# A change to a kernel

A Trainium2 kernel in raw Bass. Each change is traced through the code before it is run; then its result is given, and at the end why.

## The inputs

From the reference program:

~~~python
D_MODEL = 1024
BATCH = 1
SEQ = 256
DEPTH = 2
N_META = 16
LEAD = 128
PAD = LEAD - N_META
Q_BLOCK = 128
CHUNK = 64
EPS = 1e-6
NEG_INF = -1e30
MLA_HEADS = 8
MLA_Q_LORA = 256
MLA_KV_LORA = 128
MLA_NOPE = 64
MLA_ROPE = 32
MLA_V = 64
MLA_QK = MLA_NOPE + MLA_ROPE
MLA_VW = MLA_HEADS * MLA_V
ROPE_THETA = 10000.0
GLA_HEADS = 4
GLA_DK = 64
GLA_DV = 128
GLA_KW = GLA_HEADS * GLA_DK
GLA_VW = GLA_HEADS * GLA_DV
GLA_GATE_RANK = 16
GLA_GATE_NORM = 16.0
HGRN_HEADS = 4
HGRN_DK = 128
HGRN_DV = 128
HGRN_KW = HGRN_HEADS * HGRN_DK
HGRN_VW = HGRN_HEADS * HGRN_DV
N_BRANCH = 3
IN_SPLITS = (MLA_Q_LORA, MLA_KV_LORA, MLA_ROPE, GLA_KW, GLA_KW, GLA_VW, GLA_GATE_RANK, GLA_VW, HGRN_KW, HGRN_KW, HGRN_VW, HGRN_VW, N_BRANCH * D_MODEL)
IN_COLS = sum(IN_SPLITS)
D_FF = 2816
N_EXPERTS = 8
TOP_K = 2
D_EXPERT = 3584
MOE_BLOCK = 128
N_DENSE = (DEPTH + 1) // 2
N_MOE = DEPTH // 2
kernel_name = 'hybrid_mla_gla_hgrn2_moe_block'
~~~

The reference program's inputs, by name, type and shape:

~~~text
x: float32 [1, 256, 1024]
meta_tokens: float32 [16, 1024]
attn_norm: float32 [2, 1024]
w_in: float32 [2, 1024, 7088]
mla_cq_norm: float32 [2, 256]
w_mla_uq: float32 [2, 256, 768]
mla_ckv_norm: float32 [2, 128]
w_mla_ukv: float32 [2, 128, 1024]
mla_q_norm: float32 [2, 96]
mla_k_norm: float32 [2, 96]
w_gla_g2: float32 [2, 16, 256]
b_gla_g: float32 [2, 256]
gla_o_norm: float32 [2, 128]
hgrn_lower_bounds: float32 [2, 512]
hgrn_o_norm: float32 [2, 128]
w_mla_o: float32 [2, 512, 1024]
w_gla_o: float32 [2, 512, 1024]
w_hgrn_o: float32 [2, 512, 1024]
w_out: float32 [2, 1024, 1024]
ffn_norm: float32 [2, 1024]
w_ff_gate: float32 [1, 1024, 2816]
w_ff_up: float32 [1, 1024, 2816]
w_ff_down: float32 [1, 2816, 1024]
w_router: float32 [1, 1024, 8]
b_router: float32 [1, 8]
w_exp_gate: float32 [1, 8, 1024, 3584]
w_exp_up: float32 [1, 8, 1024, 3584]
w_exp_down: float32 [1, 8, 3584, 1024]
~~~

## The kernel

This version passes the check below. Parts that the changes do not touch are left out, as marked.

~~~python
from contextlib import ExitStack
import concourse.bass as bass
import numpy as np
from concourse import mybir
F32, F32R, I32 = mybir.dt.float32, mybir.dt.float32r, mybir.dt.int32
ALU = mybir.AluOpType
ACT = mybir.ActivationFunctionType
AX = mybir.AxisListType
P = 128
D = 1024
KD = D // P
META = 16
SEQ = 256
T = META + SEQ
DEPTH = 2
EPS = 1e-6
NEG = -1e30
GUARD = 40.0
HEADS, NOPE, ROPE, VDIM = 8, 64, 32, 64
QK = NOPE + ROPE
CH = 64
NCH = 5
LP = NCH * CH
OFF = CH - META
GLA_DK = 64
FF = 2816
NF = FF // P
NE = 8
DE = 3584
SWAP = np.roll(np.arange(ROPE), ROPE // 2)
COL = dict(dq=0, dkv=256, kr=384, gq=416, gk=672, gv=928, gd=1440, r=1456,
           hq=1968, hf=2480, hi=2992, hg=3504, gate=4016)
BLOCKS = ((0, META), (META, P), (META + P, P))
RAW, HI, LOOK, LOOK_LO = 6, 4, 3, 2
MRAW, MHI, MLOOK = 7, 6, 4
EC = 512
N_BL = DE // EC
GU = 4 * N_BL
N_DN = DE // P // 2
ITEM = GU + N_DN
GATHER_AT = 34
PCOL = {}
def param_columns():
    at = 0
    for name, n in (("attn", 8), ("ffn", 8), ("cq", 2), ("ckv", 1), ("qn", 1), ("kn", 1), ("bg", 2),
                    ("glao", 1), ("hgrno", 1), ("lb", 4)):
        PCOL[name] = at
        at += n
    return at
NPAR = param_columns()
def chunk_cols(c):
    if c == 0:
        return slice(OFF, CH), slice(0, META)
    return slice(c * CH, (c + 1) * CH), slice(META + (c - 1) * CH, META + c * CH)
def live(layer, kind):
    return slice(META if layer == DEPTH - 1 and kind in ("gate", "r", "hg", "wo", "wout") else 0, T)
def asks(layer):
    return META if layer == DEPTH - 1 else 0
def layer_jobs(layer):
    def run(kind, *which):
        return [(kind, i) for i in which]
# ... lines 62 to 71 left out
def ff_jobs(layer):
    jobs = []
    for f in range(NF):
        jobs += [("fg", f), ("fu", f)]
    jobs += [("fd", 3 * m + j) for m in range(8) for j in range(3)]
    return [(layer, k, i) for k, i in jobs]
def tile_shape(kind, i):
    if kind == "wo":
        return 4, 256
    if kind == "fd":
        return min(8, NF - 8 * (i % 3)), P
    return KD, P
# ... lines 84 to 89 left out
    elif kind in ("fg", "fu"):
# ... lines 91 to 104 left out
        elif kind in ("f", "q"):
# ... lines 106 to 110 left out
def mla_steps(layer):
    out = [("ss", 0), ("vm", 0)]
    for h in range(0, HEADS, 2):
        for s in ("qk", "nrm", "sc", "rc", "pt"):
            out += [(s, h), (s, h + 1)]
        out += [("pv", h + 1)]
    return [(layer, s, i) for s, i in out + [("ot", t) for t in range(4)]]
def la_steps(layer, unit):
    if unit == 0:
        at = [("gz", 0, 3), ("scan", 0, 5), ("mul1", 0, 10), ("mul2", 0, 12), ("mul3", 0, 14)]
        vt = 20
    else:
        at = [("pre", 0, 5), ("scan", 0, 6), ("mul1", 0, 9), ("mul2", 0, 11), ("mul3", 0, 12)]
# ... lines 124 to 133 left out
LATE = dict(ss=(0, 1), vm=(1, 0), qk=(0, 1), nrm=(0, 1), sc=(2, 1), rc=(1, 0), pt=(1, 1), pv=(0, 1),
            gz=(0, 1), scan=(1, 0), mul1=(0, 1), mul2=(1, 0), mul3=(0, 1), vt=(0, 0), kt=(0, 0), o=(0, 1), n=(0, 0))
def build_schedule():
    jobs = []
    side = {}
    for layer in range(DEPTH):
# ... lines 140 to 143 left out
        mla = mla_steps(layer)
        at = 2 * (g0 + kinds.index(("gd", 0))) + 2
        end = 2 * (g0 + kinds.index(("wo", 11))) + 1
        heads = [s for s in mla if s[1] != "ot"]
        for n, s in enumerate(heads):
            side.setdefault(at + n * (end - at) // len(heads), []).append(s)
        for s in mla[len(heads):]:
            side.setdefault(end + s[2] // 2, []).append(s)
        for unit, first in enumerate((("gd", 0), ("f", 0), ("f", 2))):
            for s, n in la_steps(layer, unit):
                side.setdefault(2 * (g0 + kinds.index(first)) + n, []).append(s)
        if layer % 2 == 0:
            jobs += ff_jobs(layer)
    order = [(slot, s) for slot in sorted(side) for s in side[slot]]
    shares = dict(pe={}, act={}, dve={})
    for slot, s in order:
        for engine, late in zip(shares, (0, *LATE.get(s[1], (0, 0)))):
            shares[engine].setdefault(slot + late, []).append(s)
    return jobs, shares
def bass_hybrid_trunk(nc, A, out):
    jobs, shares = build_schedule()
    NG = len(jobs)
    parts, outputs, of_job = 0, 0, []
    nexp, nsilu, ngate = 0, 0, 0
    for layer, kind, i in jobs:
# ... lines 169 to 177 left out
    def J(layer, kind, i):
        return of_job[place[(layer, kind, i)]]
    def takes(part, s):
        return s[1] in part and (s[1] != "kt" or part is PE_PART or (part is ACT_PART) == (s[0] % 3 == 1))
    PE_PART = {"ss", "vm", "qk", "nrm", "sc", "pt", "pv", "gz", "vt", "kt", "ds", "a", "o", "n"}
    ACT_PART = {"ss", "vm", "qk", "nrm", "sc", "rc", "pt", "ot", "gz", "pre", "scan", "mul1", "mul2", "vt", "kt",
                "o"}
    DVE_PART = {"ss", "qk", "nrm", "sc", "rc", "pt", "pv", "ot", "gz", "scan", "mul1", "mul2", "mul3", "kt",
                "ds", "a", "o", "n"}
    number = {}
    count = dict(mla=[0, 0, 0], la=[0, 0, 0])
    MLA_NAMES = {"ss", "vm", "qk", "nrm", "sc", "rc", "pt", "pv", "ot"}
    for e, (engine, have) in enumerate(zip(shares, (PE_PART, ACT_PART, DVE_PART))):
        for slot in sorted(shares[engine]):
            for s in shares[engine][slot]:
                c = count["mla" if s[1] in MLA_NAMES else "la"]
                c[e] += takes(have, s)
                number.setdefault(s, [0, 0, 0])[e] = c[e]
    def N(where, name, i, engine):
        return number[(where, name, i)][("pe", "act", "dve").index(engine)]
    ORDER = {1: 0, 2: 1, 0: 2}
    def mixed_by(layer, b, m):
        return 16 * layer + 8 * (ORDER[b] - 1) + m + 1
    def heads_of(unit):
        return 4 if unit % 3 == 0 else 2
    with ExitStack() as ctx:
        def sb(name, shape, dt=F32, c=ctx):
            return c.enter_context(nc.sbuf_tensor(name, shape, dt))
        def sem(name):
            return ctx.enter_context(nc.semaphore(name))
        bank = [ctx.enter_context(nc.psum_tensor(f"bank{i}", [P, 512], F32)) for i in range(8)]
# ... lines 209 to 211 left out
        C = sb("C", [P, A["consts"].shape[1]])
# ... lines 213 to 215 left out
        eps = sb("eps", [P, 1])
# ... lines 217 to 219 left out
        def gate_of(b, m):
            return (O[:, m // 4, m % 4, :], mixed[:, m, :], gt[:, m, :])[b]
        cc = {}
        at = 0
# ... lines 224 to 226 left out
        ident, ones = C[:, cc["ident"]], C[:, cc["ones"]]
# ... lines 228 to 234 left out
        UH = sb("UH", [P, KD, T], F32R, mix)
        UL = sb("UL", [P, KD, T], F32R, mix)
        ez = sb("ez", [P, 2, T], c=mix)
        tok = ExitStack()
        OH = sb("OH", [P, 4, T], F32R, tok)
        OL = sb("OL", [P, 4, T], F32R, tok)
        Q, K, G, B, X, QE, KE = (sb(n, [P, 2, LP], c=tok) for n in ("Q", "K", "G", "B", "X", "QE", "KE"))
# ... lines 242 to 244 left out
        VT = sb("VT", [P, 4, T], c=tok)
        V = sb("V", [P, 2, 512], c=tok)
        V0 = sb("V0", [META, 512], c=tok)
        KLT = sb("KLT", [P, 4, 256], c=tok)
        S = sb("S", [P, 4, 4, P], c=tok)
        AT = sb("AT", [P, 2, T], c=tok)
        AT_RT = sb("AT_RT", [P, 2, T], c=tok)
# ... lines 252 to 254 left out
        O = sb("O", [P, 2, 4, T], c=tok)
        dqT = sb("dqT", [P, 3, T], c=tok)
        rin = gt[:, 3:5, :]
        wuq = sb("wuq", [P, 2, HEADS * P], c=tok)
        wukv = sb("wukv", [P, HEADS * (NOPE + VDIM)], c=tok)
        vtok = sb("vtok", [P, 3, 512], c=tok)
        qk = sb("qk", [QK, 2, 2, T], c=tok)
        kr_keep = sb("kr_keep", [QK, T], c=tok)
        kr_sq = kr_keep[0:ROPE, :]
        qsq = sb("qsq", [P, 2, 2, T + 4], c=tok)
        k_gain = sb("k_gain", [P, DEPTH], c=tok)
        pr = sb("pr", [P, 2, 432], c=tok)
        mx = sb("mx", [P, 2, 3], c=tok)
        sm = sb("sm", [P, 2, 3], c=tok)
        ptf = sb("ptf", [P, 2, 384], c=tok)
        ptm = sb("ptm", [META, 2, T], c=tok)
        OT = sb("OT", [P, 4, T], c=tok)
        tok.close()
        dense = ExitStack()
        HH = sb("HH", [P, NF, T], F32R, dense)
        HL = sb("HL", [P, NF, T], F32R, dense)
        XH = sb("XH", [P, KD, T], F32R, dense)
        XL = sb("XL", [P, KD, T], F32R, dense)
# ... lines 278 to 296 left out
        MC = sb("MC", [P, P * 3])
        iota, tri, least = MC[:, 0:P], MC[:, P:2 * P], MC[:, 2 * P:2 * P + NE]
        rt = sb("rt", [P, 14, 2, NE])
        slot, top = sb("slot", [P, 2, 2]), sb("top", [P, 2, 4])
        row_r, slot_min = sb("row_r", [P, 2]), sb("slot_min", [P, 2])
        pair = sb("pair", [P, 2, 2, 2])
# ... lines 303 to 310 left out
        slots = nc.dram_tensor("slots", (13 * P, 2), F32, kind="Internal").ap()
        u_rows = nc.dram_tensor("u_rows", (3 * P, D), F32, kind="Internal").ap()
        y_rows = nc.dram_tensor("y_rows", (3 * P, D), F32, kind="Internal").ap()
# ... lines 314 to 329 left out
        kr_read, kr_made = sem("kr_read"), sem("kr_made")
        f_ready, lb_exp, lb_sub, lb_ready = sem("f_ready"), sem("lb_exp"), sem("lb_sub"), sem("lb_ready")
        mla_psum, mla_act, mla_dve = sem("mla_psum"), sem("mla_act"), sem("mla_dve")
        la_psum, la_act, la_dve = sem("la_psum"), sem("la_act"), sem("la_dve")
        act_step, dve_step = sem("act_step"), sem("dve_step")
# ... lines 335 to 353 left out
            def __init__(self, eng, s):
                self.eng, self.s, self.n = eng, s, 0
            def __call__(self, ins):
                ins.then_inc(self.s, 1)
                self.n += 1
            def wait(self):
                self.eng.wait_ge(self.s, self.n)
        def drained(eng, o):
            eng.wait_ge(bank_free[o % 2], o // 2 + 1)
        def tile_source(layer, kind, i):
            r, c = tile_shape(kind, i)
            return A["w_dense"][place[(layer, kind, i)], :, 0:r * c].rearrange("p (r c) -> p r c", r=r), (r, c)
        def expert_chunk(e, k):
            return A["w_exp"][bass.ds(e, 1), k, :, :].rearrange("o p c -> (o p) c")
# ... lines 368 to 373 left out
        for g, (_, kind, i) in enumerate(jobs):
# ... lines 375 to 379 left out
        def squares_of_act(phase, m):
            return KD * phase - KD // 2 + m + 1 if phase else m // 2 + 1
# ... lines 382 to 412 left out
            def load_chunk(e, k):
                sp.dma_start(mraw[k % MRAW][:], expert_chunk(e, k)).then_inc(mlanded[k % MRAW], 16)
# ... lines 415 to 479 left out
            def load_pairs(i):
                pool.dma_start(this_pair[:], slots[bass.ds(i * P, P), :]).then_inc(pairs_loaded, 16)
                pool.dma_start(next_pair[:], slots[bass.ds(i * P + P, P), :]).then_inc(pairs_loaded, 16)
                pool.wait_ge(pairs_loaded, i * 32 + 32)
                pool.sem_inc(this_made, 1)
            def next_rows(i):
                load_pairs(i)
                pool.wait_ge(x_gathered, i * 2 + 2)
                pool.sem_inc(row_step, 1)
                pool.indirect_dma_start(xtok[:], None, u_rows[:],
                                        bass.IndirectOffsetOnAxis(next_row[:, 0:1], 0)).then_inc(rows_landed, 16)
            def add_rows(i):
                pool.wait_ge(y_half_made, i * 2 + 4)
                pool.sem_inc(row_step, 1)
                pool.indirect_dma_start(y_rows[:], bass.IndirectOffsetOnAxis(this_row[:, 0:1], 0), ysb[:], None,
                                        compute_op=ALU.add).then_inc(y_added, 16)
                pool.wait_ge(y_added, i * 16 + 16)
                pool.sem_inc(rows_added, 1)
# ... lines 498 to 514 left out
        def _(act):
            st = Steps(act, act_step)
            A_ = nc.scalar.activation
            def split_hi(g):
                layer, kind, i = jobs[g]
                n = tile_source(layer, kind, i)[1]
                n = n[0] * n[1]
                act.wait_ge(landed[g % RAW], 16 * (g // RAW + 1))
                if g >= HI:
                    act.wait_ge(stream_done, of_job[g - HI]["part"] + of_job[g - HI]["parts"])
                A_(hi[g % HI][:, 0:n], raw[g % RAW][:, 0:n], ACT.Copy).then_inc(hi_made, 1)
            def square(phase, m):
                if phase == 0:
                    act.wait_ge(x_landed[m // 2], 16)
                else:
                    drained(act, norm_after[phase] + m)
                A_(gt[:, m, :], hT[:, m, :], ACT.Square).then_inc(norm_sq, 1)
            def raw_hi(m):
                drained(act, norm_after[1] + m)
                A_(XH[:, m, :], hT[:, m, :], ACT.Copy,
                   scale=par[:, 0, PCOL["ffn"] + m:PCOL["ffn"] + m + 1]).then_inc(x_hi, 1)
            def root(phase):
                act.wait_ge(norm_sum, phase + 1)
                st(A_(rr[:], bank[2][:, 0:T], ACT.Ln, bias=eps[:, 0:1], scale=1.0 / D))
                st.wait()
                A_(rr[:], rr[:], ACT.Exp, scale=-0.5).then_inc(norm_r, 1)
            def norm(phase):
                if phase:
                    square(phase, KD - 1)
                root(phase)
                for k in range(KD):
                    act.wait_ge(u_whole, KD * whole_before[phase] + k + 1)
                    A_(UH[:, k, :], mixed[:, k, :], ACT.Copy).then_inc(u_hi, 1)
            def sigmoid(x, ps, made, read):
                A_(x, ps, ACT.Relu, bias=guard[:, 0:1]).then_inc(read[0], 1)
                act.wait_ge(*read)
                st(A_(x, x, ACT.Exp, bias=guard[:, 0:1], scale=-1.0))
                st.wait()
                st(A_(x, x, ACT.Ln, bias=1.0))
                st.wait()
                A_(x, x, ACT.Exp, scale=-1.0).then_inc(made, 1)
            def evacuate(g):
                layer, kind, i = jobs[g]
# ... lines 558 to 565 left out
                if kind in ("dq", "dkv"):
                    t = i if kind == "dq" else 2
                    st(A_(dqT[:, t, :], ps, ACT.Copy))
                    A_(gt[:, t, :], ps, ACT.Square).then_inc(free, 1)
                elif kind == "gq":
                    A_(Q[:, i, OFF:LP], ps, ACT.Copy, scale=GLA_DK ** -0.5).then_inc(free, 1)
                elif kind == "gd":
                    st(A_(gdT[:], ps[0:16], ACT.Copy))
                    if layer:
                        act.wait_ge(mla_dve, N(layer - 1, "qk", HEADS - 1, "dve"))
                    A_(kr_sq, ps[NOPE:QK], ACT.Square).then_inc(kr_read, 1)
                elif kind == "v":
                    A_(VT[:, i if i < 4 else (i - 4) % 2, :], ps, ACT.Copy).then_inc(free, 1)
                elif kind == "f":
                    sigmoid(X[:, i % 2, OFF:LP], ps, f_sig, (free, o // 2 + 1))
                elif kind == "fg":
# ... lines 582 to 588 left out
                elif kind == "gate":
# ... lines 590 to 592 left out
                    elif b == 2 and m < 5:
                        act.wait_ge(mla_dve, N(layer, "ss", 0, "dve"))
                    sigmoid(gate_of(b, m)[:, c], ps, gate_made, (free, o // 2 + 1))
            def mixture_hi(g):
                layer, kind, i = jobs[g]
                if kind == "wo" and ORDER[i // 4] == 2:
                    for m in (2 * i, 2 * i + 1):
                        act.wait_ge(mix_done, mixed_by(layer, 0, m))
                        c = live(layer, kind)
                        A_(UH[:, m, c], mixed[:, m, c], ACT.Copy).then_inc(mixed_hi, 1)
            def mla(layer, name, i):
                p = i % 2
                Ma, Mb = bank[2 + 2 * p], bank[3 + 2 * p]
                if name in PE_PART:
                    act.wait_ge(mla_psum, N(layer, name, i, "pe"))
                if name == "ss":
                    st(A_(rin[:, 0, :], bank[2][:, 0:T], ACT.Ln, bias=eps[:, 0:1], scale=1.0 / 256))
                    st(A_(rin[:, 1, :], bank[3][:, 0:T], ACT.Ln, bias=eps[:, 0:1], scale=1.0 / 128))
                    st.wait()
                    A_(rin, rin, ACT.Exp, scale=-0.5).then_inc(mla_act, 1)
                elif name == "vm":
                    st(A_(vtok[0:META, 0, :], bank[4][0:META, :], ACT.Copy))
                    st(A_(vtok[:, 1, :], bank[5][:], ACT.Copy))
                    A_(vtok[:, 2, :], bank[2][:], ACT.Copy).then_inc(mla_act, 1)
                elif name == "qk":
                    if i >= 2:
                        act.wait_ge(mla_psum, N(layer, "sc", i - 2, "pe"))
                    st(A_(qk[0:NOPE, p, 0, :], Ma[0:NOPE, 0:T], ACT.Copy))
                    A_(qsq[0:QK, p, 0, 0:T], Ma[0:QK, 0:T], ACT.Square).then_inc(mla_act, 1)
                elif name == "nrm":
                    n = T + 2 + (asks(layer) == 0)
                    r = qsq[:, p, 1, 0:n]
                    st(A_(r, Mb[:, 0:n], ACT.Ln, bias=eps[:, 0:1], scale=1.0 / QK))
                    st.wait()
                    A_(r, r, ACT.Exp, scale=-0.5).then_inc(mla_act, 1)
                elif name == "sc":
                    act.wait_ge(mla_dve, N(layer, "sc", i, "dve"))
                    st(A_(pr[:, p, 0:272], pr[:, p, 0:272], ACT.Exp, bias=mx[:, p, 0:1], accum_out=sm[:, p, 0:1]))
                    ins = A_(pr[:, p, 272:416], pr[:, p, 272:416], ACT.Exp, bias=mx[:, p, 1:2],
                             accum_out=sm[:, p, 1:2])
                    if asks(layer) == 0:
                        st(ins)
                        ins = A_(pr[0:META, p, 416:432], pr[0:META, p, 416:432], ACT.Exp, bias=mx[0:META, p, 2:3],
                                 accum_out=sm[0:META, p, 2:3])
                    ins.then_inc(mla_act, 1)
                elif name == "rc":
                    act.wait_ge(mla_dve, N(layer, name, i, "dve"))
                    st(A_(pr[:, p, 0:272], pr[:, p, 0:272], ACT.Copy, scale=sm[:, p, 0:1]))
                    ins = A_(pr[:, p, 272:416], pr[:, p, 272:416], ACT.Copy, scale=sm[:, p, 1:2])
                    if asks(layer) == 0:
                        st(ins)
                        ins = A_(pr[0:META, p, 416:432], pr[0:META, p, 416:432], ACT.Copy, scale=sm[0:META, p, 2:3])
                    ins.then_inc(mla_act, 1)
                elif name == "pt":
                    A_(ptf[:, p, :], Mb[:, 0:384], ACT.Copy).then_inc(mla_act, 1)
                elif name == "ot":
                    act.wait_ge(mla_dve, N(layer, "pv", 2 * i + 1, "dve"))
                    act.wait_ge(stream_done, J(layer, "wo", 11)["part"] + 2)
                    A_(OH[:, i, asks(layer):], OT[:, i, asks(layer):], ACT.Copy).then_inc(mla_act, 1)
            def la(unit, name, i):
                scale = 1.0 / 16 if unit % 3 == 0 else 1.0
                layer = unit // 3
                L = bank[6 + i % 2]
# ... lines 656 to 702 left out
            def expert_hi(k, landings):
                act.wait_ge(mlanded[k % MRAW], landings)
                A_(mhi[k % MHI][:], mraw[k % MRAW][:], ACT.Copy).then_inc(mhi_made, 1)
# ... lines 706 to 749 left out
            def gathered_hi(first):
                for half in range(2):
                    act.wait_ge(x_gathered, first + half)
                    A_(xh[:, 4 * half:4 * half + 4, :].rearrange("p k s -> p (k s)"), bank[4 + half][:],
                       ACT.Copy).then_inc(xh_made, 1)
# ... lines 755 to 795 left out
        def _(dve):
            st = Steps(dve, dve_step)
            E = nc.vector
            TT, TS, STT, CP = E.tensor_tensor, E.tensor_scalar, E.scalar_tensor_tensor, E.tensor_copy
            def split_lo(g):
                layer, kind, i = jobs[g]
                n = tile_source(layer, kind, i)[1]
                n = n[0] * n[1]
                dve.wait_ge(hi_made, g + 1)
                TT(lo[g % RAW][:, 0:n], raw[g % RAW][:, 0:n], hi[g % HI][:, 0:n].bitcast(F32),
                   ALU.subtract).then_inc(lo_made, 1)
            def norm(phase, gain):
                dve.wait_ge(norm_r, phase + 1)
                for k in range(KD + 2):
                    if k < KD:
                        STT(mixed[:, k, :], hT[:, k, :], gain[:, k:k + 1], rr[:], ALU.mult, ALU.mult).then_inc(u_whole, 1)
                    if k >= 2:
                        m = k - 2
                        dve.wait_ge(u_hi, KD * whole_before[phase] + m + 1)
                        TT(UL[:, m, :], mixed[:, m, :], UH[:, m, :].bitcast(F32), ALU.subtract).then_inc(u_ready, 1)
            def polish(roots):
                for r, a, x, n in roots:
                    st(STT(a, r, -0.5 / n, r, ALU.mult, ALU.mult))
                st.wait()
                for r, a, x, n in roots:
                    st(STT(a, x, EPS * n, a, ALU.add, ALU.mult))
                st.wait()
                for r, a, x, n in roots:
                    st(STT(r, a, 1.5, r, ALU.add, ALU.mult))
                st.wait()
            def zero_pads():
                for t in (Q, K, G):
                    st(E.memset(t[:, :, 0:OFF], 0.0))
                st(E.memset(AT[:], 0.0))
                st(E.memset(KLT[:], 0.0))
                st(E.memset(rl[:], 0.0))
            def evacuate(g):
# ... lines 833 to 840 left out
                if kind == "gk":
                    dve.wait_ge(stream_done, j["part"] + 1)
                    CP(K[:, i, OFF:LP], ps).then_inc(free, 1)
                elif kind == "gd":
                    for n, t in ((0, "qn"), (1, "kn")):
                        g_ = par[NOPE:P, layer, PCOL[t]:PCOL[t] + 1]
                        if n == 0:
                            st(TS(turn[:, n, :], C[NOPE:P, cc["cos"]], g_, None, ALU.mult))
                        else:
                            st(TS(turn[:, n, :], C[NOPE:P, cc["cos"]], g_, QK ** -0.5, ALU.mult, ALU.mult))
                    st(STT(k_gain[0:NOPE, layer:layer + 1], par[0:NOPE, layer, PCOL["qn"]:PCOL["qn"] + 1], QK ** -0.5,
                           par[0:NOPE, layer, PCOL["kn"]:PCOL["kn"] + 1], ALU.mult, ALU.mult))
                    st.wait()
                    dve.wait_ge(kr_read, layer + 1)
                    st(TT(kr_keep[NOPE:QK, :], ps[NOPE:QK], AT_RT[NOPE:QK, 1, :], ALU.mult))
                    TT(ptf[NOPE:QK, 0, 0:T], ps[QK:P], AT_RT[QK:P, 1, :], ALU.mult).then_inc(free, 1)
                    drained(dve, o)
                    st.wait()
                    st(TT(kr_keep[NOPE:QK, :], kr_keep[NOPE:QK, :], ptf[NOPE:QK, 0, 0:T], ALU.add))
                    st.wait()
                elif kind == "q":
                    dve.wait_ge(logit_read, j["exp"] + 1)
                    CP(Q[:, i % 2, OFF:LP], ps).then_inc(free, 1)
                elif kind in ("r", "hg"):
                    dve.wait_ge(logit_read, j["exp"] + 1)
                    x = O[:, 0 if kind == "r" else 1, i, c]
# ... lines 867 to 882 left out
                elif kind in ("wout", "fd"):
# ... lines 884 to 886 left out
                    if kind == "wout" and layer == DEPTH - 1:
                        drained(dve, o)
                        TS(mixed[:, m, c], hT[:, m, c], gains[-1][:, m:m + 1], None, ALU.mult).then_inc(u_whole, 1)
                elif kind == "fg":
                    dve.wait_ge(stream_done, j["part"] + 1)
# ... lines 892 to 905 left out
            def raw_lo(m):
                dve.wait_ge(x_hi, m + 1)
                STT(XL[:, m, :], hT[:, m, :], par[:, 0, PCOL["ffn"] + m:PCOL["ffn"] + m + 1],
                    XH[:, m, :].bitcast(F32), ALU.mult, ALU.subtract).then_inc(x_ready, 1)
            def finish(g):
# ... lines 911 to 924 left out
                if kind == "f":
# ... lines 926 to 931 left out
                    st.wait()
                    TS(K[:, t, OFF:LP], x, -1.0, 1.0, ALU.mult, ALU.add).then_inc(f_ready, 1)
                elif kind == "q":
                    dve.wait_ge(exp_made, j["exp"] + 1)
# ... lines 936 to 949 left out
            def mla(layer, name, i):
# ... lines 951 to 953 left out
                if name == "ss":
                    dve.wait_ge(mla_act, N(layer, name, i, "act"))
                    for t in range(3):
                        g = par[:, layer, PCOL["cq"] + t:PCOL["cq"] + t + 1] if t < 2 else gain("ckv")
                        ins = STT(dqT[:, t, :], dqT[:, t, :], g, rin[:, t // 2, :], ALU.mult, ALU.mult)
                        if t < 2:
                            st(ins)
                        else:
                            ins.then_inc(mla_dve, 1)
                elif name == "qk":
                    dve.wait_ge(mla_psum, N(layer, name, i - p, "pe"))
                    if i >= 2:
                        dve.wait_ge(mla_psum, N(layer, "sc", i - 2, "pe"))
                    st(CP(qk[0:NOPE, p, 1, :], bank[5][NOPE * p:NOPE * p + NOPE, 0:T]))
                    st(CP(qsq[NOPE:QK, p, 1, 0:T], kr_sq))
                    st.wait()
                    st(TT(qsq[0:NOPE, p, 1, 0:T], qk[0:NOPE, p, 1, :], qk[0:NOPE, p, 1, :], ALU.mult))
                    dve.wait_ge(mla_act, N(layer, name, i, "act"))
                    st(TT(qk[NOPE:QK, p, 0, :], Ma[NOPE:QK, 0:T], AT_RT[NOPE:QK, 0, :], ALU.mult))
                    st(TT(ptf[NOPE:QK, p, 0:T], Ma[QK:P, 0:T], AT_RT[QK:P, 0, :], ALU.mult))
                    st.wait()
                    TT(qk[NOPE:QK, p, 0, :], qk[NOPE:QK, p, 0, :], ptf[NOPE:QK, p, 0:T], ALU.add).then_inc(mla_dve, 1)
                elif name == "nrm":
                    dve.wait_ge(mla_act, N(layer, name, i, "act"))
                    n = T + 2 + (asks(layer) == 0)
                    polish([(qsq[:, p, 1, 0:n], ptf[:, p, 0:n], Mb[:, 0:n], QK)])
                    st(STT(qk[0:NOPE, p, 1, :], qk[0:NOPE, p, 1, :], k_gain[0:NOPE, layer:layer + 1],
                           qsq[0:NOPE, p, 1, 0:T], ALU.mult, ALU.mult))
                    TT(qk[NOPE:QK, p, 1, :], kr_keep[NOPE:QK, :], qsq[NOPE:QK, p, 1, 0:T],
                       ALU.mult).then_inc(mla_dve, 1)
                elif name == "sc":
                    dve.wait_ge(mla_psum, N(layer, name, i, "pe"))
                    mask = C[:, cc["smask"]]
                    for b, (rows, c0, c1) in enumerate(((P, 0, 272), (P, 272, 416), (META, 416, 432))[:2 + (asks(layer) == 0)]):
                        q_r = qsq[0:rows, p, 1, T + b:T + b + 1]
                        st(STT(pr[0:rows, p, c0:c1], Ma[0:rows, c0:c1], q_r, mask[0:rows, c0:c1], ALU.mult, ALU.add))
                    st.wait()
                    st(E.tensor_reduce(mx[:, p, 0:1], pr[:, p, 0:272], AX.X, ALU.max, negate=True))
                    ins = E.tensor_reduce(mx[:, p, 1:2], pr[:, p, 272:416], AX.X, ALU.max, negate=True)
                    if asks(layer) == 0:
                        st(ins)
                        ins = E.tensor_reduce(mx[0:META, p, 2:3], pr[0:META, p, 416:432], AX.X, ALU.max, negate=True)
                    ins.then_inc(mla_dve, 1)
                elif name == "rc":
                    dve.wait_ge(mla_act, N(layer, "sc", i, "act"))
                    ins = E.reciprocal(sm[:, p, 0:2], sm[:, p, 0:2])
                    if asks(layer) == 0:
                        st(ins)
                        ins = E.reciprocal(sm[0:META, p, 2:3], sm[0:META, p, 2:3])
                    ins.then_inc(mla_dve, 1)
                elif name == "pt":
                    dve.wait_ge(mla_psum, N(layer, name, i, "pe"))
                    CP(ptm[:, p, asks(layer):], Ma[0:META, asks(layer):T]).then_inc(mla_dve, 1)
                elif name == "pv":
                    dve.wait_ge(mla_psum, N(layer, name, i, "pe"))
                    CP(OT[:, i // 2, asks(layer):], bank[2][:, asks(layer):T]).then_inc(mla_dve, 1)
                elif name == "ot":
                    dve.wait_ge(mla_act, N(layer, name, i, "act"))
                    c = slice(asks(layer), T)
                    TT(OL[:, i, c], OT[:, i, c], OH[:, i, c].bitcast(F32), ALU.subtract).then_inc(mla_dve, 1)
            def la(unit, name, i):
                layer, u = divmod(unit, 3)
                L = bank[6 + i % 2]
# ... lines 1017 to 1031 left out
                        st(E.tensor_tensor_scan(B[:, t, :], C[:, cc["reset"]], G[:, t, :], 0.0, ALU.mult, ALU.add))
# ... lines 1033 to 1140 left out
            def expert_lo(k, made):
                dve.wait_ge(mhi_made, made)
                TT(mlo[k % MRAW][:], mraw[k % MRAW][:], mhi[k % MHI][:].bitcast(F32),
                   ALU.subtract).then_inc(mlo_made, 1)
# ... lines 1145 to 1171 left out
            R = lambda n: rt[:, n, :, :]
# ... lines 1173 to 1176 left out
            def pick_first(which, values, eq, sel):
                st(E.tensor_reduce(top[:, :, which:which + 1], values, AX.X, ALU.max))
                st.wait()
                st(TT(eq, values, top[:, :, which:which + 1].broadcast_to([P, 2, NE]), ALU.is_equal))
                st.wait()
                for b in range(2):
                    st(E.tensor_tensor_scan(tmp[:, b, :], eq[:, b, :], eq[:, b, :], 0.0, ALU.add, ALU.bypass))
                st.wait()
                st(STT(sel, tmp, 1.0, eq, ALU.is_equal, ALU.mult))
                st.wait()
# ... lines 1187 to 1218 left out
            def gathered_lo(first):
                for half in range(2):
                    dve.wait_ge(xh_made, first + half)
                    TT(xl[:, 4 * half:4 * half + 4, :].rearrange("p k s -> p (k s)"), bank[4 + half][:],
                       xh[:, 4 * half:4 * half + 4, :].rearrange("p k s -> p (k s)").bitcast(F32),
                       ALU.subtract).then_inc(xl_made, 1)
# ... lines 1225 to 1275 left out
        def _(pe):
            MM, TR = pe.matmul, pe.transpose
            def norm(phase):
                for k in range(1, KD, 2) if phase == 0 else (KD - 2, KD - 1):
                    ins = sum_squares(phase, k)
                ins.then_inc(norm_sum, 1)
            def sum_squares(phase, m):
                if phase and m < KD - 1:
                    pe.wait_ge(sq_added, (KD - 2) * phase)
                    return MM(bank[2][:, 0:T], ones, gt[:, 0, :], start=True, stop=False)
                if phase == 0:
                    pe.wait_ge(pair_added, m // 2 + 1)
                else:
                    pe.wait_ge(norm_sq, squares_of_act(phase, m))
                return MM(bank[2][:, 0:T], ones, gt[:, m, :], start=phase == 0 and m == 1, stop=m == KD - 1)
            def product(ps, g, k, row, xh_, xl_, first, last, c0=0):
                h, l = hi[g % HI][:, c0:c0 + P], lo[g % RAW][:, c0:c0 + P]
                MM(ps, h, xh_, start=first, stop=False)
                MM(ps, h, xl_, start=False, stop=False)
                return MM(ps, l, xh_, start=False, stop=last)
# ... lines 1296 to 1339 left out
            def mla(layer, name, i):
                p = i % 2
                Ma, Mb = bank[2 + 2 * p], bank[3 + 2 * p]
                if name == "ss":
# ... lines 1344 to 1346 left out
                    MM(bank[2][:, 0:T], ones, gt[:, 1, :], start=False, stop=True)
                    MM(bank[3][:, 0:T], ones, gt[:, 2, :], start=True, stop=True).then_inc(mla_psum, 1)
                elif name == "vm":
                    pe.wait_ge(mla_dve, N(layer, "ss", 0, "dve"))
                    pe.wait_ge(small_landed, 48 * (layer + 1))
                    for b, (c0, n) in enumerate(BLOCKS):
                        ins = MM(bank[(4, 5, 2)[b]][0:n, :],
                                 dqT[:, 2, c0:c0 + n], wukv[:, HEADS * NOPE:], start=True, stop=True)
                    ins.then_inc(mla_psum, 1)
                elif name == "qk":
                    if i < 2:
                        pe.wait_ge(mla_act, N(layer, "vm", 0, "act"))
                    else:
                        pe.wait_ge(mla_dve, N(layer, "pv", i - p - 1, "dve"))
                    for t in range(2):
                        ins = MM(Ma[:, 0:T], wuq[:, t, i * P:(i + 1) * P], dqT[:, t, :], start=t == 0, stop=t == 1)
                    if p == 0:
                        ins = MM(bank[5][:, 0:T], wukv[:, i * NOPE:(i + 2) * NOPE], dqT[:, 2, :], start=True, stop=True)
                    ins.then_inc(mla_psum, 1)
                elif name == "nrm":
                    pe.wait_ge(mla_act, N(layer, "qk", i, "act"))
                    pe.wait_ge(mla_dve, N(layer, "qk", i, "dve"))
                    for b, c0 in enumerate((META + P, META) if asks(layer) else (META + P, META, 0)):
                        MM(Mb[:, T + b:T + b + 1], qsq[0:QK, p, 0, c0:c0 + P], ones[0:QK, 0:1], start=True, stop=True)
                    MM(Mb[:, 0:T], ones[0:QK, :], qsq[0:QK, p, 1, 0:T], start=True, stop=True).then_inc(mla_psum, 1)
                elif name == "sc":
                    pe.wait_ge(mla_dve, N(layer, "nrm", i, "dve"))
                    q_, k_ = qk[:, p, 0, :], qk[:, p, 1, :]
                    MM(Ma[:, 0:272], q_[:, 144:272], k_, start=True, stop=True)
                    ins = MM(Ma[:, 272:416], q_[:, 16:144], k_[:, 0:144], start=True, stop=True)
                    if asks(layer) == 0:
                        ins = MM(Ma[0:META, 416:432], q_[:, 0:16], k_[:, 0:16], start=True, stop=True)
                    ins.then_inc(mla_psum, 1)
                elif name == "pt":
                    pe.wait_ge(mla_act, N(layer, "rc", i, "act"))
                    TR(Mb[:, 0:128], pr[:, p, 288:416], ident)
                    TR(Mb[:, 128:256], pr[:, p, 16:144], ident)
# ... lines 1384 to 1386 left out
                    if asks(layer) == 0:
                        ins = TR(Ma[0:META, 0:16], pr[0:META, p, 416:432], ident[0:META, 0:META])
                    ins.then_inc(mla_psum, 1)
                elif name == "pv":
                    pe.wait_ge(mla_act, N(layer, "pt", i, "act"))
                    pe.wait_ge(mla_dve, N(layer, "pt", i, "dve"))
                    for b, (lo_, n, keys) in enumerate(((asks(layer), META, ptm), (META, P, ptf), (META + P, P, ptf))):
                        for q in range(2):
                            c = slice((i - 1 + q) * VDIM, (i + q) * VDIM)
                            w_ = (slice(asks(layer), T), slice(0, 256), slice(256, 384))[b]
                            ins = MM(bank[2][VDIM * q:VDIM * q + VDIM, lo_:T], vtok[0:n, b, c], keys[0:n, q, w_],
                                     start=b == 0, stop=b == 2)
                    ins.then_inc(mla_psum, 1)
            def la(unit, name, i):
                layer, u = divmod(unit, 3)
                L = bank[6 + i % 2]
# ... lines 1403 to 1481 left out
            def keep_busy(n):
                for _ in range(n):
                    MM(bank[3][:, 0:T], ez[:, 0, 0:P], ez[:, 0, :], start=True, stop=True)
# ... lines 1485 to 1490 left out
            def logits(k):
                pe.wait_ge(u_whole, KD * whole_before[len(norm_before) + 1] + k + 1)
                for b in range(2):
                    ins = MM(bank[4 + b][:, 0:NE], mixed[:, k, META + b * P:META + (b + 1) * P], wr[:, k, :],
                             start=k == 0, stop=k == KD - 1)
                return ins
# ... lines 1497 to 1526 left out
            def turn_tokens(src, first, b, done):
                for half in range(2):
                    for k in range(4):
                        ins = TR(bank[first + half][:, k * P:(k + 1) * P],
                                 src[:, 4 * half + k, META + b * P:META + (b + 1) * P], ident)
                    ins.then_inc(done, 1)
# ... lines 1533 to 1547 left out
            def gather():
                for half in range(2):
                    for k in range(4):
                        for b in range(2):
                            c0 = (4 * half + k) * P
                            ins = MM(bank[4 + half][:, k * P:(k + 1) * P], utok[:, b, c0:c0 + P], sel[:, b, :],
                                     start=b == 0, stop=b == 1)
                    ins.then_inc(x_gathered, 1)
            def turn_rows():
                for half in range(2):
                    for k in range(4):
                        c0 = (4 * half + k) * P
                        ins = TR(bank[4 + half][:, k * P:(k + 1) * P], xtok[:, c0:c0 + P], ident)
                    ins.then_inc(x_gathered, 1)
# ... lines 1562 to 1611 left out
                            ins = TR(bank[6][:, f * P:(f + 1) * P], hs[:, f * P:(f + 1) * P], ident)
                        ins.then_inc(h_turned, 1)
                    if k == GATHER_AT:
                        pe.wait_ge(rows_landed, i * 16 + 16)
                        turn_rows()
CONSTS = [("ident", P), ("ones", P), ("cos", T), ("smask", 432), ("cmask", P),
          ("reset", LP)]
def constants():
    c = {n: np.zeros((P, w), np.float32) for n, w in CONSTS}
    p = np.arange(P)
    c["ident"][p, p] = 1
    c["ones"][:] = 1
    half = ROPE // 2
    inv = np.float32(10000.0) ** (-np.arange(half, dtype=np.float32) / np.float32(half))
    ang = np.arange(T, dtype=np.float32)[None, :] * inv[:, None].astype(np.float32)
    c["cos"][NOPE:QK] = np.concatenate([np.cos(ang)] * 2)
    c["cos"][QK:P] = np.concatenate([-np.sin(ang), np.sin(ang)])
    for c0, q0, n in ((0, META + P, T), (T, META, META + P), (T + META + P, 0, META)):
        c["smask"][:, c0:c0 + n] = np.where(np.arange(n)[None, :] <= q0 + p[:, None], 0, NEG)
    j, i = np.arange(CH)[:, None], np.arange(CH)[None, :]
    c["cmask"][0:CH, 0:CH] = j <= i
    c["cmask"][CH:P, CH:P] = j <= i
    c["reset"][:] = (np.arange(LP) % CH != 0)[None, :]
    out = np.concatenate([c[n] for n, _ in CONSTS], 1).astype(np.float32)
    moe = np.concatenate([np.tile(np.arange(P)[None, :], (P, 1)), p[:, None] < p[None, :],
                          np.zeros((P, P))], 1).astype(np.float32)
    moe[:, 2 * P] = -1
    return out, moe
WEIGHTS = ["w_gla_g2", "w_router", "b_router"]
def expert_chunks(a):
    gu = [np.asarray(a[n])[0].reshape(NE, 2, 4, P, N_BL, EC).transpose(0, 4, 1, 3, 2, 5)
          for n in ("w_exp_gate", "w_exp_up")]
    gu = np.stack(gu, 2).reshape(NE, GU, P, 2048)
    dn = np.asarray(a["w_exp_down"])[0].reshape(NE, N_DN, 2, P, D).transpose(0, 1, 3, 2, 4).reshape(NE, N_DN, P, 2048)
    return np.ascontiguousarray(np.concatenate([gu, dn], 1))
def lay_out(a):
    ins = {n: np.ascontiguousarray(a[n]) for n in WEIGHTS + []}
# ... lines 1649 to 1655 left out
        for layer in range(DEPTH):
# ... lines 1657 to 1669 left out
    for g, (layer, kind, i) in enumerate(jobs):
# ... lines 1671 to 1681 left out
def kernel(**inputs):
    import concourse.bacc as _bacc
    from concourse.bass_utils import run_bass_kernel_spmd as _run
    nc = _bacc.Bacc("TRN2", target_bir_lowering=False, num_devices=1)
    arrays = {f"in_{n}": a for n, a in lay_out(inputs).items()}
    A = {n[3:]: nc.dram_tensor(n, a.shape, mybir.dt.from_np(a.dtype), kind="ExternalInput").ap()
         for n, a in arrays.items()}
    out = nc.dram_tensor("out", (1, SEQ, D), F32, kind="ExternalOutput").ap()
    bass_hybrid_trunk(nc, A, out)
    return _run(nc, [arrays], core_ids=[0]).results[0]["out"]
~~~

## The check

Each version is built for the chip and then run in the instruction-level simulator with its race detector on. The run must end, and the outputs must be finite and agree with the reference within bounds. A version can fail by a data race, a semaphore race, a deadlock, NaN or inf, wrong values, a read of memory that it has not written, or a refusal by the build. The simulator fills memory that was never written with NaN and refuses most reads of bytes that still belong to an earlier tile.

## Change 1, to the kernel above

~~~diff
--- before.py
+++ after.py
@@ -147,6 +147,10 @@
         heads = [s for s in mla if s[1] != "ot"]
         for n, s in enumerate(heads):
             side.setdefault(at + n * (end - at) // len(heads), []).append(s)
+        for n, (_, s, i) in enumerate(heads):
+            if s == "nrm" and i % 2 == 0:
+                slot = at + n * (end - at) // len(heads)
+                side[slot].insert(side[slot].index((layer, s, i)) + 1, (layer, "ks", i))
         for s in mla[len(heads):]:
             side.setdefault(end + s[2] // 2, []).append(s)
         for unit, first in enumerate((("gd", 0), ("f", 0), ("f", 2))):
@@ -182,11 +186,11 @@
     PE_PART = {"ss", "vm", "qk", "nrm", "sc", "pt", "pv", "gz", "vt", "kt", "ds", "a", "o", "n"}
     ACT_PART = {"ss", "vm", "qk", "nrm", "sc", "rc", "pt", "ot", "gz", "pre", "scan", "mul1", "mul2", "vt", "kt",
                 "o"}
-    DVE_PART = {"ss", "qk", "nrm", "sc", "rc", "pt", "pv", "ot", "gz", "scan", "mul1", "mul2", "mul3", "kt",
+    DVE_PART = {"ss", "qk", "ks", "nrm", "sc", "rc", "pt", "pv", "ot", "gz", "scan", "mul1", "mul2", "mul3", "kt",
                 "ds", "a", "o", "n"}
     number = {}
     count = dict(mla=[0, 0, 0], la=[0, 0, 0])
-    MLA_NAMES = {"ss", "vm", "qk", "nrm", "sc", "rc", "pt", "pv", "ot"}
+    MLA_NAMES = {"ss", "vm", "qk", "ks", "nrm", "sc", "rc", "pt", "pv", "ot"}
     for e, (engine, have) in enumerate(zip(shares, (PE_PART, ACT_PART, DVE_PART))):
         for slot in sorted(shares[engine]):
             for s in shares[engine][slot]:
@@ -261,12 +265,14 @@
         qk = sb("qk", [QK, 2, 2, T], c=tok)
         kr_keep = sb("kr_keep", [QK, T], c=tok)
         kr_sq = kr_keep[0:ROPE, :]
-        qsq = sb("qsq", [P, 2, 2, T + 4], c=tok)
         k_gain = sb("k_gain", [P, DEPTH], c=tok)
+        odd_r = sb("odd_r", [P, 2, 4], c=tok)
         pr = sb("pr", [P, 2, 432], c=tok)
         mx = sb("mx", [P, 2, 3], c=tok)
         sm = sb("sm", [P, 2, 3], c=tok)
         ptf = sb("ptf", [P, 2, 384], c=tok)
+        qsq = sb("qsq", [P, 2, 2, T + 4], c=tok)
+        k_sum, rope_sum, pair_r = qsq[:, 0, 1, :], qsq[:, 1, 1, :], ptf[:, 0, 0:T + 4]
         ptm = sb("ptm", [META, 2, T], c=tok)
         OT = sb("OT", [P, 4, T], c=tok)
         tok.close()
@@ -571,8 +577,6 @@
                     A_(Q[:, i, OFF:LP], ps, ACT.Copy, scale=GLA_DK ** -0.5).then_inc(free, 1)
                 elif kind == "gd":
                     st(A_(gdT[:], ps[0:16], ACT.Copy))
-                    if layer:
-                        act.wait_ge(mla_dve, N(layer - 1, "qk", HEADS - 1, "dve"))
                     A_(kr_sq, ps[NOPE:QK], ACT.Square).then_inc(kr_read, 1)
                 elif kind == "v":
                     A_(VT[:, i if i < 4 else (i - 4) % 2, :], ps, ACT.Copy).then_inc(free, 1)
@@ -613,16 +617,25 @@
                 elif name == "vm":
                     st(A_(vtok[0:META, 0, :], bank[4][0:META, :], ACT.Copy))
                     st(A_(vtok[:, 1, :], bank[5][:], ACT.Copy))
+                    st(A_(rope_sum[:, 0:T], bank[3][:, 0:T], ACT.Copy))
                     A_(vtok[:, 2, :], bank[2][:], ACT.Copy).then_inc(mla_act, 1)
                 elif name == "qk":
                     if i >= 2:
                         act.wait_ge(mla_psum, N(layer, "sc", i - 2, "pe"))
                     st(A_(qk[0:NOPE, p, 0, :], Ma[0:NOPE, 0:T], ACT.Copy))
-                    A_(qsq[0:QK, p, 0, 0:T], Ma[0:QK, 0:T], ACT.Square).then_inc(mla_act, 1)
+                    ins = A_(qsq[0:QK, p, 0, 0:T], Ma[0:QK, 0:T], ACT.Square)
+                    if p == 0:
+                        st(ins)
+                        ins = A_(k_sum[:, 0:T], bank[5][:, 0:T], ACT.Square)
+                    ins.then_inc(mla_act, 1)
                 elif name == "nrm":
-                    n = T + 2 + (asks(layer) == 0)
-                    r = qsq[:, p, 1, 0:n]
-                    st(A_(r, Mb[:, 0:n], ACT.Ln, bias=eps[:, 0:1], scale=1.0 / QK))
+                    n = 2 + (asks(layer) == 0)
+                    if p == 0:
+                        act.wait_ge(mla_dve, N(layer, "ks", i, "dve"))
+                        x, r = k_sum[:, 0:T + n], pair_r[:, 0:T + n]
+                    else:
+                        x, r = Mb[:, T:T + n], odd_r[:, 0, 0:n]
+                    st(A_(r, x, ACT.Ln, bias=eps[:, 0:1], scale=1.0 / QK))
                     st.wait()
                     A_(r, r, ACT.Exp, scale=-0.5).then_inc(mla_act, 1)
                 elif name == "sc":
@@ -850,13 +863,17 @@
                             st(TS(turn[:, n, :], C[NOPE:P, cc["cos"]], g_, QK ** -0.5, ALU.mult, ALU.mult))
                     st(STT(k_gain[0:NOPE, layer:layer + 1], par[0:NOPE, layer, PCOL["qn"]:PCOL["qn"] + 1], QK ** -0.5,
                            par[0:NOPE, layer, PCOL["kn"]:PCOL["kn"] + 1], ALU.mult, ALU.mult))
+                    st(E.memset(rope_sum[:, T:T + 4], 0.0))
                     st.wait()
                     dve.wait_ge(kr_read, layer + 1)
                     st(TT(kr_keep[NOPE:QK, :], ps[NOPE:QK], AT_RT[NOPE:QK, 1, :], ALU.mult))
                     TT(ptf[NOPE:QK, 0, 0:T], ps[QK:P], AT_RT[QK:P, 1, :], ALU.mult).then_inc(free, 1)
                     drained(dve, o)
                     st.wait()
+                    st(CP(k_gain[NOPE:P, layer:layer + 1], k_gain[0:NOPE, layer:layer + 1]))
                     st(TT(kr_keep[NOPE:QK, :], kr_keep[NOPE:QK, :], ptf[NOPE:QK, 0, 0:T], ALU.add))
+                    st.wait()
+                    st(CP(kr_keep[ROPE:NOPE, :], kr_keep[NOPE:QK, :]))
                     st.wait()
                 elif kind == "q":
                     dve.wait_ge(logit_read, j["exp"] + 1)
@@ -961,31 +978,42 @@
                         else:
                             ins.then_inc(mla_dve, 1)
                 elif name == "qk":
-                    dve.wait_ge(mla_psum, N(layer, name, i - p, "pe"))
                     if i >= 2:
                         dve.wait_ge(mla_psum, N(layer, "sc", i - 2, "pe"))
-                    st(CP(qk[0:NOPE, p, 1, :], bank[5][NOPE * p:NOPE * p + NOPE, 0:T]))
-                    st(CP(qsq[NOPE:QK, p, 1, 0:T], kr_sq))
-                    st.wait()
-                    st(TT(qsq[0:NOPE, p, 1, 0:T], qk[0:NOPE, p, 1, :], qk[0:NOPE, p, 1, :], ALU.mult))
                     dve.wait_ge(mla_act, N(layer, name, i, "act"))
                     st(TT(qk[NOPE:QK, p, 0, :], Ma[NOPE:QK, 0:T], AT_RT[NOPE:QK, 0, :], ALU.mult))
                     st(TT(ptf[NOPE:QK, p, 0:T], Ma[QK:P, 0:T], AT_RT[QK:P, 0, :], ALU.mult))
                     st.wait()
                     TT(qk[NOPE:QK, p, 0, :], qk[NOPE:QK, p, 0, :], ptf[NOPE:QK, p, 0:T], ALU.add).then_inc(mla_dve, 1)
+                elif name == "ks":
+                    n = T + 2 + (asks(layer) == 0)
+                    dve.wait_ge(mla_psum, N(layer, "nrm", i, "pe"))
+                    TT(k_sum[:, 0:n], Mb[:, 0:n], rope_sum[:, 0:n], ALU.add).then_inc(mla_dve, 1)
                 elif name == "nrm":
                     dve.wait_ge(mla_act, N(layer, name, i, "act"))
-                    n = T + 2 + (asks(layer) == 0)
-                    polish([(qsq[:, p, 1, 0:n], ptf[:, p, 0:n], Mb[:, 0:n], QK)])
-                    st(STT(qk[0:NOPE, p, 1, :], qk[0:NOPE, p, 1, :], k_gain[0:NOPE, layer:layer + 1],
-                           qsq[0:NOPE, p, 1, 0:T], ALU.mult, ALU.mult))
-                    TT(qk[NOPE:QK, p, 1, :], kr_keep[NOPE:QK, :], qsq[NOPE:QK, p, 1, 0:T],
-                       ALU.mult).then_inc(mla_dve, 1)
+                    n = 2 + (asks(layer) == 0)
+                    if p:
+                        r, a, x = odd_r[:, 0, 0:n], odd_r[:, 1, 0:n], Mb[:, T:T + n]
+                        st(STT(a, r, -0.5 / QK, r, ALU.mult, ALU.mult))
+                        st.wait()
+                        st(STT(a, x, EPS * QK, a, ALU.add, ALU.mult))
+                        st.wait()
+                        STT(r, a, 1.5, r, ALU.add, ALU.mult).then_inc(mla_dve, 1)
+                        return
+                    polish([(pair_r[:, 0:T + n], ptf[:, 1, 0:T + n], k_sum[:, 0:T + n], QK)])
+                    for q in range(2):
+                        rows = slice(NOPE * q, NOPE * q + NOPE)
+                        st(STT(qk[0:NOPE, q, 1, :], bank[5][rows, 0:T], k_gain[rows, layer:layer + 1],
+                               pair_r[rows, 0:T], ALU.mult, ALU.mult))
+                    st(TT(qk[NOPE:QK, 0, 1, :], kr_keep[ROPE:NOPE, :], pair_r[ROPE:NOPE, 0:T], ALU.mult))
+                    TT(qk[NOPE:QK, 1, 1, :], kr_keep[NOPE:QK, :], pair_r[NOPE:QK, 0:T], ALU.mult).then_inc(mla_dve, 1)
                 elif name == "sc":
                     dve.wait_ge(mla_psum, N(layer, name, i, "pe"))
                     mask = C[:, cc["smask"]]
+                    if p:
+                        dve.wait_ge(mla_dve, N(layer, "nrm", i, "dve"))
                     for b, (rows, c0, c1) in enumerate(((P, 0, 272), (P, 272, 416), (META, 416, 432))[:2 + (asks(layer) == 0)]):
-                        q_r = qsq[0:rows, p, 1, T + b:T + b + 1]
+                        q_r = odd_r[0:rows, 0, b:b + 1] if p else pair_r[0:rows, T + b:T + b + 1]
                         st(STT(pr[0:rows, p, c0:c1], Ma[0:rows, c0:c1], q_r, mask[0:rows, c0:c1], ALU.mult, ALU.add))
                     st.wait()
                     st(E.tensor_reduce(mx[:, p, 0:1], pr[:, p, 0:272], AX.X, ALU.max, negate=True))
@@ -1352,6 +1380,8 @@
                     for b, (c0, n) in enumerate(BLOCKS):
                         ins = MM(bank[(4, 5, 2)[b]][0:n, :],
                                  dqT[:, 2, c0:c0 + n], wukv[:, HEADS * NOPE:], start=True, stop=True)
+                    pe.wait_ge(kr_read, layer + 1)
+                    ins = MM(bank[3][:, 0:T], ones[0:ROPE, :], kr_sq, start=True, stop=True)
                     ins.then_inc(mla_psum, 1)
                 elif name == "qk":
                     if i < 2:
@@ -1365,10 +1395,12 @@
                     ins.then_inc(mla_psum, 1)
                 elif name == "nrm":
                     pe.wait_ge(mla_act, N(layer, "qk", i, "act"))
-                    pe.wait_ge(mla_dve, N(layer, "qk", i, "dve"))
                     for b, c0 in enumerate((META + P, META) if asks(layer) else (META + P, META, 0)):
-                        MM(Mb[:, T + b:T + b + 1], qsq[0:QK, p, 0, c0:c0 + P], ones[0:QK, 0:1], start=True, stop=True)
-                    MM(Mb[:, 0:T], ones[0:QK, :], qsq[0:QK, p, 1, 0:T], start=True, stop=True).then_inc(mla_psum, 1)
+                        ins = MM(Mb[:, T + b:T + b + 1], qsq[0:QK, p, 0, c0:c0 + P], ones[0:QK, 0:1],
+                                 start=True, stop=True)
+                    if p == 0:
+                        ins = MM(Mb[:, 0:T], C[:, cc["pair"]], k_sum[:, 0:T], start=True, stop=True)
+                    ins.then_inc(mla_psum, 1)
                 elif name == "sc":
                     pe.wait_ge(mla_dve, N(layer, "nrm", i, "dve"))
                     q_, k_ = qk[:, p, 0, :], qk[:, p, 1, :]
@@ -1615,7 +1647,7 @@
                         pe.wait_ge(rows_landed, i * 16 + 16)
                         turn_rows()
 CONSTS = [("ident", P), ("ones", P), ("cos", T), ("smask", 432), ("cmask", P),
-          ("reset", LP)]
+          ("reset", LP), ("pair", P)]
 def constants():
     c = {n: np.zeros((P, w), np.float32) for n, w in CONSTS}
     p = np.arange(P)
@@ -1631,6 +1663,7 @@
     j, i = np.arange(CH)[:, None], np.arange(CH)[None, :]
     c["cmask"][0:CH, 0:CH] = j <= i
     c["cmask"][CH:P, CH:P] = j <= i
+    c["pair"][:] = p[:, None] // NOPE == p[None, :] // NOPE
     c["reset"][:] = (np.arange(LP) % CH != 0)[None, :]
     out = np.concatenate([c[n] for n, _ in CONSTS], 1).astype(np.float32)
     moe = np.concatenate([np.tile(np.arange(P)[None, :], (P, 1)), p[:, None] < p[None, :],
~~~

### Trace

1. The diff, hunk by hunk.
- Schedule: a step "ks" goes in after each even "nrm", in the same slot; it joins `DVE_PART` and `MLA_NAMES`.
- Buffers: `odd_r` is new; `k_sum`, `rope_sum` are `qsq[:, 0, 1, :]`, `qsq[:, 1, 1, :]`; `pair_r` is `ptf[:, 0, 0:T + 4]`.
- ACT "gd": the wait on the last layer's DVE "qk" goes.
- ACT "vm": `bank[3]` is copied to `rope_sum`. ACT "qk", p = 0: `bank[5]` is squared into `k_sum`. ACT "nrm": writes `pair_r` (p = 0) or `odd_r` (p = 1).
- DVE "gd": memset of the `rope_sum` tail, copies into `k_gain[64:128]` and `kr_keep[32:64]`.
- DVE "qk": loses its `mla_psum` wait and three key instructions. "ks" is new. "nrm" p = 0 builds both heads' keys from `bank[5]`; p = 1 polishes `odd_r`. "sc" reads the new scales.
- PE "vm": a sum of `kr_sq` into `bank[3]`. PE "nrm": the `mla_dve` wait goes; a "pair" matmul for p = 0.
- Constants: "pair", block-diagonal in blocks of 64.

2. Order and counts. "ks" has no entry in `LATE`, so DVE takes it in the slot of nrm(i), while DVE "nrm" is one slot late. The DVE program order per pair is qk0, qk1, ks0, nrm0, nrm1, or qk0, ks0, qk1, nrm0, nrm1 where slots allow. qk1 precedes nrm0, because both are late by 1 and `heads` lists qk1 first. ks0 waits on PE nrm0, which waits on ACT qk0; ACT nrm0 waits on ks0. No cycle appears in the printed lines. The slot numbers come from `layer_jobs` and `build_schedule`, partly left out. ACT and PE make no increment for "ks", matching `takes`.

3. Do ACT and DVE meet in `bank[5]`? For p = 1, `Mb` is `bank[5]`. For pair (0,1): PE qk0 writes columns 0:272; ACT qk0 squares them. PE nrm1 writes `Mb[:, T + b:T + b + 1]`, columns 272..274 (272..273 in layer 1), after `pe.wait_ge(mla_act, N(layer, "qk", i, "act"))`, which covers ACT qk0's read, as ACT's queue is in order.

4. DVE nrm0 now reads `bank[5][rows, 0:T]` in two STTs, covering partitions 0:64 and 64:128, all four quadrants. Its only cross-engine wait is `dve.wait_ge(mla_act, N(layer, name, i, "act"))`, ACT nrm0. ACT nrm0 waits on PE nrm0 and ks0. Is PE nrm1 ordered against DVE nrm0? PE nrm1 waits only on ACT qk1; its DVE wait is removed. Nothing on the path to DVE nrm0 waits on PE nrm1's increment unless ks0 follows it, and ks0 waits on `N(layer, "nrm", i, "pe")` with i = 0 only. So the PE write to `bank[5]` columns 272+ and the DVE read of columns 0:272 have no semaphore path either way.

5. Before the change, DVE's read of `bank[5]` sat in "qk", and PE nrm1 waited on DVE qk1, which closed it. That wait is the removed line. The Trainium skill, page "PSUM — Partial Sum Buffer", states that two engines on one bank and quadrant at once collide even at disjoint columns, reads against reads included.

6. ACT nrm1 as well: `x, r = Mb[:, T:T + n], odd_r[:, 0, 0:n]` reads `bank[5]` on 128 partitions. It waits only on PE nrm1 and follows ACT nrm0. ACT nrm0's increment releases DVE nrm0, whose `bank[5]` reads come after three polish steps. No wait joins ACT nrm1 and DVE nrm0. The short ACT read probably ends first in time, but that is timing, not ordering. This is a second unordered pair in one bank, in every pair of heads (0,1) to (6,7) and both layers.

7. Do ACT and DVE meet on `Ma` or `bank[3]`? DVE "qk" waits on ACT qk(i), which waits on PE qk(i), so dropping the `mla_psum` wait is covered. PE nrm0 writes `bank[3]` after ACT qk0, which follows ACT vm's copy of `bank[3]`. ks0 reads it after PE nrm0; PE pt0 rewrites it after ACT rc0, later than DVE sc0. Closed.

8. `k_sum`. ACT qk0 writes 0:272, PE nrm0 reads it after its wait, ks0 overwrites 0:n after PE nrm0's last matmul, ACT nrm0 reads after ks0. The next write, ACT qk2, waits on PE sc0, which waits on DVE nrm0. Closed.

9. `pair_r` aliases `ptf[:, 0]`. DVE qk0 uses `ptf[NOPE:QK, 0, 0:T]` as scratch; ACT nrm0 writes `pair_r` after ks0. With slot(qk0) + 1 ≤ slot(nrm0) qk0 precedes ks0 on DVE; with crowded slots it need not, and the slot values are left out. ks0's increment also does not follow an `st.wait()` on qk0's final add. DVE sc0 reads `pair_r[.., T + b]`; ACT pt0 overwrites `ptf[:, 0, :]` after PE pt0, ACT rc0, DVE rc0, later than sc0. The polish scratch `ptf[:, 1]` follows qk1's final add on the same engine with no wait naming that add, a write after read.

10. The removed PE wait also ordered qk's rope rows: PE sc(i) waits on DVE nrm(i), later on DVE than qk(i). sc1 reads keys written in nrm0, which precedes nrm1. Closed by the count.

11. `rope_sum`. The tail memset in "gd" precedes ks0 on DVE with `st.wait()`; ACT vm writes 0:272 before ACT qk0, hence before PE nrm0 and ks0. PE's `bank[3]` matmul in vm follows the wait on DVE ss, which follows ACT ss's read. `kr_sq` is now read only by PE vm after `kr_read`; what orders layer 1's ACT write after layer 0's PE read is the chain of `mla_psum` waits on ACT, so dropping that wait is sound.

12. Operands. `kr_keep[32:64]` with `pair_r[32:64]`, and `kr_keep[64:96]` with `pair_r[64:96]`, start in equal quadrants; `k_gain[rows]` matches `pair_r[rows]`. Each STT has at most one PSUM input. Values: partitions 0:64 of `pair_r` hold head p = 0's root, 64:128 head p = 1's; the 32:64 and 64:96 slices pick the right heads. The tail adds zero to the query sums. Growth is 32 bytes for `odd_r` and 512 for "pair" per partition; the total cannot be formed.

13. Weighing. Values and operands hold, and no deadlock shows. The fault present on every schedule is steps 4 to 6: `bank[5]` is read by DVE nrm0 with no ordering against PE nrm1's write or ACT nrm1's read, first at heads (0,1) of layer 0. The `ptf` aliasing of step 9 is only possible and ranks below. The forecast is a data race reported as a PSUM bank conflict; a pass would need the detector to treat disjoint columns as separate.

Verdict before the run: it fails with a data race (chance of passing: 22 in 100).

### Result

The version failed with a data race.

~~~text
PsumBankConflict: PSUM bank conflict (core 0): DVE READ(bank5) and the earlier PE WRITE(bank5) both use PSUM bank 5, partitions 0-31, and nothing orders them: the earlier instruction is PE instruction #283 and engine DVE is only synchronized with PE instructions through #256.
Prior Instruction I-7004 :  PE Matmult out=[dt.float32@bank5_set+274:[[512, 128], [1, 1]]] in=[dt.float32@C_set+128:[[1536, 96], [1, 1]], dt.float32@qsq_set+552:[[1104, 96], [1, 128]]] start_tensor_calc=True stop_tensor_calc=True tile_size=(128, 128) tile_position=(0, 0)  update:S[mla_psum]++1
Current Instruction I-4187 : DVE TensorScalarPtr wait:S[dve_step]>=44 out=[dt.float32@qk_set+272:[[1088, 64], [1, 272]]] in=[dt.float32@bank5_set:[[512, 64], [1, 272]], dt.float32@k_gain_set:[[2, 64], [1, 1]], dt.float32@ptf_set:[[768, 64], [1, 272]]] op0=AluOpType.mult reverse0=False op1=AluOpType.mult reverse1=False apply_transpose=False is_tensor_scalar_addr=False is_scalar_tensor_tensor=True is_tensor_tensor_scan=False negate_second_output=False  update:S[dve_step]++1
~~~

## Trying a fix

Steps 4 and 5 found it: PE #283, output `bank5_set+274`, is the third query-sum matmul of PE "nrm" for head 1; DVE reads `bank5_set` for head 0's key and has seen PE through #256 only. The repair tried here orders these and step 6's ACT read; one PE wait does both.

~~~diff
--- before.py
+++ after.py
@@ -1396,4 +1396,6 @@
                 elif name == "nrm":
                     pe.wait_ge(mla_act, N(layer, "qk", i, "act"))
+                    if p:
+                        pe.wait_ge(mla_dve, N(layer, "nrm", i - 1, "dve"))
                     for b, c0 in enumerate((META + P, META) if asks(layer) else (META + P, META, 0)):
                         ins = MM(Mb[:, T + b:T + b + 1], qsq[0:QK, p, 0, c0:c0 + P], ones[0:QK, 0:1],
~~~

Odd PE "nrm" now writes `bank[5]` only after DVE has finished both key reads, and ACT's odd read follows that write. DVE's even "nrm" needs only the even PE "nrm", "ks" and ACT, so these steps form no cycle. The risk is a slot deadlock: DVE is one slot late. PE "pv" already waits on the preceding "pt", also one slot late, which makes that unlikely. A hidden second fault remains possible; the `ptf` reuse is covered by the counted `mla_dve` increments. Chance of passing: 85 in 100.

The patched version passed the check.

The run confirms that the one PE wait orders the reported pair and that no deadlock follows; that it also orders step 6's ACT and DVE reads is read from the code. The patched version was not run on a chip. The patch cures the fault and keeps the whole change. It gives up the overlap of odd PE "nrm" with even DVE "nrm". "Head 1" and "head 0" are inferred: `qsq_set+552` fixes only p = 1. The deadlock forecast rested on left-out slot numbers.

## Why change 1 failed

The rule that decides the case is in the Trainium skill, page "PSUM — Partial Sum Buffer": two engines in one bank and quadrant need ordering even at disjoint columns. Before the change `pe.wait_ge(mla_dve, N(layer, "qk", i, "dve"))` protected these lines, because DVE read the keys in "qk".

On a chip, by that page, an overlap in time raises `PSUM_COLLISION` and corrupts the read (not run).

The trace in hindsight. The forecast was right. Step 4 decided it, with step 3's columns and step 5's removed wait. The result settles step 13's doubt: the detector counts disjoint columns of one bank as a conflict. Step 6's ACT and DVE pair was not reported; the patched version orders it too, since ACT's odd "nrm" follows the PE write that now waits, and it was not run alone. Step 9's `ptf` worry is answered where DVE "qk" precedes "ks": the count that ACT awaits on `mla_dve` includes the earlier "qk" increments. Steps 2 and 9 rested on left-out slot numbers, and step 6's "probably ends first" was a guess about timing.

To carry over. When a PSUM read moves to a later step or a cross-engine wait is dropped, resolve aliases such as `Mb` to bank numbers for each parity and list every other engine's access to that bank while the data is live, disjoint columns included. Each such pair that shares a 32-partition quadrant of the bank needs a semaphore path, or else a different bank or quadrant.
